# A change to a kernel

A Trainium2 kernel in raw Bass. Each change is traced through the code before it is run; then its result is given, and at the end why.

## The inputs

From the reference program:

~~~python
D_MODEL = 1024
BATCH = 1
SEQ = 512
DEPTH = 2
N_MIXERS = 2
D_FF = 4 * D_MODEL
NORM_EPS = 1e-6
GLA_HEADS = 4
GLA_DK = D_MODEL // 2 // GLA_HEADS
GLA_DV = D_MODEL // GLA_HEADS
GLA_GATE_RANK = 16
GLA_TAU = 16.0
GLA_CHUNK = 64
GLA_IN = 2 * GLA_HEADS * GLA_DK + 2 * D_MODEL + GLA_GATE_RANK
DIFF_HEADS = 8
DIFF_DH = D_MODEL // DIFF_HEADS // 2
DIFF_DV = 2 * DIFF_DH
DIFF_IN = 3 * D_MODEL
ROPE_THETA = 500000.0
ROPE_DIM = DIFF_DH // 4
Q_BLOCK = 128
N_GLA = (DEPTH + 1) // 2
N_DIFF = DEPTH // 2
DEPTH_2 = 1
CHUNK = 64
A_HEADS = 4
A_HEAD_DIM = 128
A_WIDTH = A_HEADS * A_HEAD_DIM
A_KV_RANK = 128
IDX_HEADS = 8
IDX_DIM = 64
TOPK_MAX = 256
B_HEADS = 4
B_KEY_DIM = 128
B_VAL_DIM = 128
B_WIDTH = B_HEADS * B_VAL_DIM
B_FORGET = B_HEADS * B_KEY_DIM
D_MIX = A_WIDTH + B_WIDTH
REL_BUCKETS = 32
REL_MAX_DIST = 256
DEEPNORM_ALPHA = (2.0 * DEPTH_2) ** 0.25
DEEPNORM_BETA = (8.0 * DEPTH_2) ** -0.25
LN_EPS = 1e-5
RMS_EPS = 1e-6
_drawn_inputs = setup_inputs
def setup_inputs(seed=0):
    out = dict(first_inputs(seed))
    for name, value in second_inputs(seed + 1).items():
        if name != "x":
            out[name + "_2"] = value
    return out
def setup_inputs(seed=0):
    import zlib
    import numpy as np
    out = dict(_drawn_inputs(seed))
    spreads = {}
    factors = {'gla_b_a': 4.622,
     'gla_b_r': 8.0,
     'gla_norm_g': 5.562,
     'diff_subln_g': 5.791,
     'w_uk_2': 3.377,
     'kv_norm_g_2': 8.0,
     'rel_bias_2': 8.0,
     'lb_logits_2': 5.344,
     'hgrn_norm_g_2': 5.994,
     'ln_b_2': 2.869}
    for name, (base, spread) in spreads.items():
        noise = np.random.default_rng([zlib.crc32(name.encode()), seed]).standard_normal(out[name].shape)
        drawn = base * np.exp(spread * noise) if base else spread * noise
        out[name] = __import__('jax').numpy.asarray(drawn.astype(out[name].dtype))
    for name, factor in factors.items():
        out[name] = (out[name] * factor).astype(out[name].dtype)
    return out
~~~

## The kernel

This version passes the check below. Parts that the changes do not touch are left out, as marked.

~~~python
import math
from contextlib import ExitStack
import numpy as np
import concourse.bass as bass
from concourse import mybir
F = mybir.dt.float32
R = mybir.dt.float32r
I32 = mybir.dt.int32
U32 = mybir.dt.uint32
ALU = mybir.AluOpType
ACT = mybir.ActivationFunctionType
AX = mybir.AxisListType
P = 128
T = 512
EPS = 1e-6
LN_EPS = 1e-5
LAMBDA_INIT = 0.8 - 0.6 * math.exp(-0.3)
ALPHA = 2.0 ** 0.25
# ... lines 19 to 26 left out
VEC = {"n00": (0, 8), "n01": (8, 8), "n10": (16, 8), "n11": (24, 8), "fin": (32, 8),
       "ada_b": (40, 96), "b_a": (136, 4), "b_r": (140, 8), "gla_g": (148, 2), "sub_g": (150, 1),
       "kv_g": (151, 1), "hg_g": (152, 4), "lb": (156, 8)}
NVEC = 164
CON = {"scan": (0, 512), "lev": (512, 7 * 128), "ident": (1408, 128), "tri": (1536, 128),
       "adm": (1664, 128), "cau": (1792, 128), "freq": (1920, 1)}
NCON = 1921
# ... lines 34 to 44 left out
class Signals:
# ... lines 46 to 58 left out
    def done(self, name, *key):
        stage = self.STAGES.get(name.split("_")[0])
        of = f"{stage}_{self.engine}" if stage else name
        self.order += 1
        return self.count_up(of, name, key, 1, self.engine, self.order)
    def landed(self, name, *key):
        return self.count_up("dma_" + name, name, key, 16, "", 0)
# ... lines 66 to 70 left out
    def at(self, name, *key):
        return (name, key) + self.table.get((name, key), ("", 0, "", 0))
# ... lines 73 to 78 left out
    def wait_ge(self, *events):
        if not self.real:
            return
        for name, key, of, value, engine, order in events:
            assert value > 0, (name, key)
            if value <= self.value.get(of, 0) or engine and order <= self.order.get(engine, 0):
                continue
            self.op.wait_ge(self.sig.sem(of), value)
            self.value[of] = value
            if engine:
                self.order[engine] = order
# ... lines 90 to 94 left out
    def take(self, key, *ends):
        i = self.n % len(self.bufs)
        self.n += 1
        self.place[key] = i
        before, self.ends[i] = self.ends.get(i, self.first), ends
        return self.bufs[i], [self.sig.at(*e) for e in before]
    def buf(self, key):
        return self.bufs[self.place.get(key, 0)]
# ... lines 103 to 126 left out
HALF = (slice(0, T // 2), slice(T // 2, T))
# ... lines 128 to 158 left out
ADA_TILES = [(0, 8 * a + j) for j in range(8) for a in (1, 0)] + [(t // 48, t % 48) for t in range(16, 96)]
# ... lines 160 to 172 left out
def build(nc, D, out):
    ctx = ExitStack()
    with ctx:
        sig = Signals(lambda n: ctx.enter_context(nc.semaphore(n)))
        at, done, landed = sig.at, sig.done, sig.landed
        def sb(name, shape, dt=F, c=ctx):
            return c.enter_context(nc.sbuf_tensor("sb_" + name, shape, dt))
        X = sb("X", [P, 8, T])
        Hh, Hl = sb("Hh", [P, 8, T], R), sb("Hl", [P, 8, T], R)
        Oh, Ol = sb("Oh", [P, 8, T], R), sb("Ol", [P, 8, T], R)
        with ExitStack() as place:
            Wh = sb("Wh", [P, 4, 8, 128], R, place)
        sb("three_of_Wh", [P, 3072])
        CB = sb("CB", [P, 1024])
        with ExitStack() as place:
            Wl = sb("Wl", [P, 4, 8, 128], R, place)
        sb("three_of_Wl", [P, 3072])
        con = sb("con", [P, NCON])
        RAW = sb("RAW", [P, 3, 1024])
        vec = sb("vec", [P, NVEC])
        ones = sb("ones", [P, 128])
# ... lines 194 to 199 stand in the diff
        SSQ = sb("SSQ", [P, T])
        RS = sb("RS", [P, T])
        TMA = sb("TMA", [P, 5, T])
        TMD = sb("TMD", [P, 2, T])
        hgs = sb("hgs", [P, 4])
        lst, lmv = sb("lst", [P, 4, 12]), sb("lmv", [P, 4, 4])
        PS = ctx.enter_context(nc.psum_tensor("PS", [P, 8, T], F))
        ada_ctx, gla_ctx, diff_ctx, third_ctx, later_ctx = (ExitStack() for _ in range(5))
        ARW = sb("ARW", [P, 3, 1024], c=ada_ctx)
        with gla_ctx:
            qd, ki, ksT, sct = (sb(n, [P, 2, T], c=gla_ctx) for n in ("qd", "ki", "ksT", "sct"))
            gvT, rg = sb("vT", [P, 2, 4, 256], c=gla_ctx), sb("rg", [P, 2, 2, T], c=gla_ctx)
            GS = sb("S", [P, 7, 256], c=gla_ctx)
            EX = sb("EX", [P, 2, 3, T], c=gla_ctx)
            gdec = sb("dec", [P, 4, 8], c=gla_ctx)
            al = sb("al", [16, T], c=gla_ctx)
            wa2 = sb("wa2", [16, T], c=gla_ctx)
# ... lines 217 to 222 left out
        with diff_ctx:
            dvT = sb("dvT", [P, 3, 4, 128], c=diff_ctx)
            RC, RSn = sb("ropec", [P, T], c=diff_ctx), sb("ropes", [P, T], c=diff_ctx)
            QK = sb("QK", [P, 2, 2, T], c=diff_ctx)
            WK = sb("WK", [P, 16, T], c=diff_ctx)
            dst = sb("st", [P, 8, 8], c=diff_ctx)
            lamb = sb("lamb", [P, 256], c=diff_ctx)
            lam2 = sb("lam2", [P, 8], c=diff_ctx)
            posi = sb("posi", [P, T], I32, c=diff_ctx)
        OV = lambda x, n: x[:, 2 * n:2 * n + 2, :].rearrange("p a (c m) -> p (a c) m", m=128)
# ... lines 233 to 238 stand in the diff
        exf = EX[:].rearrange("p a b t -> p (a b t)")
        AW += [exf[:, 1024 * n:1024 * n + 1024] for n in range(3)] + [GS[:].rearrange("p n v -> p (n v)")[:, 0:1024]]
        ada_ctx.close()
        SEL = sb("SEL", [P, 1152])
        MKP = sb("MK", [P, 1280])
        MK = [MKP[:, 64 * i * (i + 1):64 * (i + 1) * (i + 2)] for i in range(4)]
        cT, ctok = sb("cT", [P, T]), sb("ctok", [P, 4, 128])
        with later_ctx:
            WH, WL = (w + [sb(n, [P, 8, 128], R, later_ctx)[:]] for w, n in ((WH, "W4h"), (WL, "W4l")))
        WH += [Wh[:, 3]] + [OV(Hh, n) for n in range(4)]
        WL += [Wl[:, 3]] + [OV(Hl, n) for n in range(4)]
        K, Q, Bc, SH, vT = (sb(n, [P, 4, T]) for n in ("K2", "Q2", "B2", "SH", "vT2"))
        FB = sb("FB", [P, 6, T])
# ... lines 252 to 256 left out
        scr = nc.dram_tensor("scr", (4, 128, 640), F, kind="Internal").ap()
        XN = lambda i, j, s: TD.buf(("xn", i, s, j // 2))[:, HALF[j % 2]]
        rows_bank = lambda i, f: [PS[:, 1, :], G456.buf(("out", 0, 1)), PS[:, 0, :], PS[:, 7, :], G456.buf(("out", 2, 0)),
                                  TB.buf(("out", 2, 1)), G456.buf(("out", 3, 0)), TB.buf(("out", 3, 1))][2 * i + f]
        bank = lambda b: TB.buf(("turns", b)) if BANK[b] == "turns" else PS[:, BANK[b], :]
        ada_buf = lambda s: s % 11 if s < 16 else (s - 16) % 3
# ... lines 263 to 265 left out
        SCORES = lambda h, i: PS[:, 5:7, 0:256] if (h, i) == (7, 1) else {
# ... lines 267 to 272 left out
        TA = Ring(sig, [TMA[:, i, :] for i in range(5)])
        TD = Ring(sig, [TMD[:, i, :] for i in range(2)], ("cact",))
        TP = Ring(sig, [TMD[:, i, :] for i in range(2)], ("c_t",))
        LAT, LSQ = TMD[:, 0, :], TMD[:, 1, :]
        WA = Ring(sig, [WK[:, i, :] for i in range(13)])
# ... lines 278 to 285 left out
        V = lambda n, j=0, k=1: vec[:, VEC[n][0] + j:VEC[n][0] + j + k]
        C = lambda n: con[:, CON[n][0]:CON[n][0] + CON[n][1]]
        ident = C("ident")
# ... lines 289 to 296 left out
        TOK = [slice(i * 128, (i + 1) * 128) for i in range(4)]
# ... lines 298 to 304 left out
        AB = [(SC[:, 0, :], MOD[:, 0, 0:8], 0, 0), (SC[:, 1, :], MOD[:, 0, 24:32], 0, 1),
# ... lines 306 to 318 left out
        where = {"iq": D["in_iq"], "c": D["in_c"], "qa": D["in_q"], "ga": D["in_ag"], "q": D["in_b"], "f": D["in_b"][4:8],
                 "i": D["in_b"][8:12], "gb": D["in_b"][12:16]}
        PLAN += [(D["in_ik"], 72) if n == "ik" else (where[n][j], 128) for n, j in ORDER_2]
        PLAN += [(D["wo_2"][slot_of(TWO_WO + j) if j < 3 else j], 128) for j in range(8)]
        def sync_program(e):
            def weights(b):
                if b >= BLOCKS:
                    return
                src, m = PLAN[b]
                if b >= FIRST:
                    e.wait_ge(at("w_lo", raw_before(b)))
                e.op.dma_start(RAWS[raw_of(b)][:, 0:8 * m], src).then_inc(*landed(f"raw{raw_of(b)}", b))
            def ada(s):
                if s >= 11:
                    e.wait_ge(at("mod", *ADA_TILES[ada_before(s)]))
                e.op.dma_start(AW[ada_buf(s)], D["ada"][ADA_TILES[s]]).then_inc(*landed(f"ada{ada_buf(s)}", s))
            def slot(b):
                weights(b + 3)
                if b in ADA_AT:
                    ada(ADA_AT[b])
            def bias_table(h):
# ... lines 340 to 346 stand in the diff
                if n == 1:
                    e.op.dma_start(vec[:], D["vec"]).then_inc(*landed("vec"))
            for j in range(8):
                ada(2 * j)
                ada(2 * j + 1)
# ... lines 352 to 358 stand in the diff
            e.op.dma_start(relb[:], D["rel"]).then_inc(*landed("rel"))
            for b in range(FIRST, FIRST + 3):
                weights(b)
            for b in range(FIRST, MLP0):
                slot(b)
            e.wait_ge(at("proj", MLP0 - 1), at("o_lo", GLA_WO, 7))
            e.op.dma_start(posi[:], D["pos"].to_broadcast([P, T])).then_inc(*landed("pos"))
            e.op.dma_start(lamb[:], D["lam"].to_broadcast([P, 256])).then_inc(*landed("lam"))
            for b in range(MLP0, DIFF):
                slot(b)
            e.wait_ge(at("mod", 1, 47))
            e.op.dma_start(hot, D["hot"]).then_inc(*landed("hot"))
# ... lines 371 to 373 left out
            e.op.dma_start(wuk[:], D["w_uk"].rearrange("p (h r) -> p h r", h=4)).then_inc(*landed("wuk"))
            e.op.dma_start(wuv[:], D["w_uv"].rearrange("p (h r) -> p h r", h=4)).then_inc(*landed("wuv"))
            for b in range(MLP1, TWO):
                if MLP1 + 8 <= b < MLP1 + 13:
                    h = b - MLP1 - 8
                    e.wait_ge(at("rel_copy", h))
                    if h < 4:
                        e.op.dma_start(scr[h][:, 0:512], TA.buf(("rel", h))).then_inc(*landed(f"scr{h}", h))
                    else:
                        e.op.dma_start(scr.rearrange("h p n -> p h n")[:, :, 512:640],
                                       four(TA.buf(("rel", h)))).then_inc(*landed(f"scr{h}", h))
                slot(b)
            for n in range(30):
                if n == 4:
                    e.wait_ge(at("ik_row"))
                    e.op.dma_start(ik[64:128, :], ik[0:64, :]).then_inc(*landed("ik"))
# ... lines 390 to 404 left out
            for n, to in enumerate((LNG, LNB)):
                ap = D["ln"]
                e.op.dma_start(to, bass.AP(tensor=ap.tensor, offset=ap.offset + n * 1024,
                                           ap=[[0, 128], [1, 1024]])).then_inc(*landed("ln", n))
            for b in range(TWO_WO + 2, BLOCKS):
                slot(b)
            for i in range(4):
                for f in range(2):
                    fs = slice(f * T, (f + 1) * T)
                    e.wait_ge(at("y", i, f))
                    e.op.dma_start(out[TOK[i], fs], Y[i][:, fs]).then_inc(*landed("out", i, f))
            e.wait_ge(at("out", 3, 1))
        def pe_program(e):
            mm = e.op.matmul
            def open_block(b):
                e.wait_ge(at("w_hi", b))
# ... lines 421 to 425 left out
            def add_k(b, k, rhs, first, last):
# ... lines 427 to 431 left out
                ins = mm(to[0:m, :], WL[si][:, k, 0:m], hi[:, k, :], start=False, stop=last)
                if last:
                    ins.then_inc(*done("proj", b))
            def add_half(b, k, rhs, s):
                hi, lo = rhs
                si, to, ts = slot_of(b), half(b, s), HALF[s]
                mm(to, WH[si][:, k, :], hi[:, k, ts], start=k == 0, stop=False)
                mm(to, WH[si][:, k, :], lo[:, k, ts], start=False, stop=False)
                e.wait_ge(at("w_lo", b))
                ins = mm(to, WL[si][:, k, :], hi[:, k, ts], start=False, stop=k == 7)
                if k == 7 and s:
                    ins.then_inc(*done("proj", b))
                elif k == 7 and b in SPLIT:
                    ins.then_inc(*done("half", b))
# ... lines 446 to 456 left out
            def first_three(b0, i):
# ... lines 458 to 461 left out
                for s in range(2):
                    for k in range(6 if s else 8):
# ... lines 464 to 466 left out
                        e.wait_ge(at("h_lo", i, k, s))
                        for b in three:
                            add_half(b, k, (Hh, Hl), s)
                for b in three:
                    for k in (6, 7):
                        e.wait_ge(at("h_lo", i, k, 1))
# ... lines 473 to 477 left out
            def turned(to, src, n=4):
                for i in range(n):
                    ins = e.op.transpose(to[:, i * 128:(i + 1) * 128], src[:, i * 128:(i + 1) * 128], ident)
                return ins
            def stat_bank(i, s):
                to, free = TB.take(("stat", i, s), ("rstd", i, s))
                e.wait_ge(*free)
            def stat_most(i, s):
                e.wait_ge(at("ssq", i, 6))
                mm(TB.buf(("stat", i, s))[:, HALF[s]], ones[:], SSQ[:, HALF[s]], start=True, stop=False)
            def stat(i, s):
                e.wait_ge(at("sq", i, 7, s))
                mm(TB.buf(("stat", i, s))[:, HALF[s]], ones[:], RS[:, HALF[s]], start=False,
                   stop=True).then_inc(*done("stat", i, s))
            def sum_over_rows(key, src, ready, banks=TB):
                to, free = banks.take(key, ("rows_ln", key))
                e.wait_ge(ready, *free)
                mm(to, ones[:], src, start=True, stop=True).then_inc(*done("rows", key))
# ... lines 496 to 524 stand in the diff
                mm(to, wa2[:, h * 128:(h + 1) * 128], al[:], start=True, stop=True).then_inc(*done("z", h))
            def gla_scores(h):
                b = h % 2
                to, free = TB.take(("gsc", h), ("g_sct", h))
                e.wait_ge(at("evac_d", GLA + 6 * h + 2), at("evac_d", GLA + 6 * h + 3), *free)
                for t in range(4):
                    ts = slice(t * 128, (t + 1) * 128)
                    ins = mm(to[:, ts], ki[:, b, ts], qd[:, b, ts], start=True, stop=True)
                ins.then_inc(*done("g_sc", h))
            def gla_states(h, n0):
                b = h % 2
# ... lines 536 to 538 left out
                for par in range(2):
                    e.wait_ge(*free[par])
                    lo = 64 * par
                    for n in [n for n in ns if n % 2 == par]:
                        w = (n - n0) // 2 * 256
                        ins = mm(to[par][:, w:w + 256], four(ksT[:, b, :])[lo:lo + 64, n // 2, :],
                                 gvT[:, b][lo:lo + 64, n // 2, :], start=True, stop=True)
                    ins.then_inc(*done("g_kv", h, n0, par))
            def gla_out(h):
# ... lines 548 to 553 left out
                for v in range(2):
                    vs = slice(v * 128, (v + 1) * 128)
                    for t in range(4):
                        to = PS[:, 6 + v, t * 128:(t + 1) * 128]
                        mm(to, gvT[:, b, t, vs], sct[:, b, t * 128:(t + 1) * 128], start=True, stop=False)
                        for n in (2 * t, 2 * t + 1):
                            if n > 0:
                                u = 64 * (n % 2)
                                ins = mm(to[:, u:u + 64], GS[:, n - 1, vs], qd[:, b, n * 64:(n + 1) * 64],
                                         start=False, stop=n % 2 == 1)
                ins.then_inc(*done("g_o", h))
            def gla_tick(n):
                for kind, a, step in due(GLA_TASKS, n):
                    if kind == "v":
                        to, free = TB.take(("gv",) + a, ("g_v",) + a)
                        e.wait_ge(at("evac_a", GLA + 6 * a[0] + a[1]), at("con"), *free)
                        turned(to, TA.buf(("gv",) + a)).then_inc(*done("g_vt", *a))
                    elif kind == "ks":
                        to, free = TB.take(("gk", a), ("g_ks", a))
                        e.wait_ge(at("g_kst", a), *free)
                        turned(to, TD.buf(("kst", a))).then_inc(*done("g_kt", a))
# ... lines 575 to 627 left out
            def diff_scores(h, *blocks):
                e.wait_ge(at("d_rope", h, 0), at("d_rope", h, 1))
                for i in blocks:
# ... lines 631 to 637 left out
                    for m in range(2):
                        r = slice(64 * m, 64 * m + 64)
                        ins = mm(SCORES(h, i)[:, m, :], QK[r, b, 0, i * 128:(i + 1) * 128], QK[r, b, 1, 0:L], start=True,
                                 stop=True)
                ins.then_inc(*done("d_sc", h, blocks[-1]))
            def diff_turn(h, *blocks):
# ... lines 644 to 646 left out
                for i in blocks:
                    e.wait_ge(at("d_p", h, i))
                    ins = turned(to[:, 384:] if i == 0 else to, WA.buf(("p1", h, i)), i + 1)
                ins.then_inc(*done("d_pt", h, blocks[0]))
            def diff_weigh(h, i):
# ... lines 652 to 655 left out
                for s in range(i + 1):
                    ins = mm(PS[:, 7, i * 128:(i + 1) * 128], dvT[:, h % 3, s, :], src[:, s * 128:(s + 1) * 128],
# ... lines 658 to 739 left out
            def rel_bias(b):
                h = b - MLP1 - 3
                if 0 <= h <= 4:
                    to, free = TB.take(("rel", h), ("rel_copy", h))
                    e.wait_ge(at("rel_rep"), at("hot"), *free)
                    if h < 4:
                        ins = mm(to, rb[:, h, :], hot[:, 0:512], start=True, stop=True)
                    else:
                        for n in range(4):
                            ins = mm(to[:, n * 128:(n + 1) * 128], rb[:, n, :], hot[:, 512:640], start=True, stop=True)
                    ins.then_inc(*done("rel_pe", h))
            mlp(MLP1, 3, rel_bias)
            def index_scores(i, heads):
                L = 128 * (i + 1)
# ... lines 754 to 759 left out
            def index_step(step):
                if step == 1:
                    to, free = TB.take("iw", ("iwt",))
                    e.wait_ge(at("evac_a", TWO + 4), *free)
                    for i in range(4):
                        ins = e.op.transpose(to[:, i * 8:(i + 1) * 8], FB[64:72, 1, i * 128:(i + 1) * 128],
# ... lines 766 to 768 left out
            def level(h, lv):
# ... lines 770 to 776 left out
                for t in range(4):
                    ts = slice(t * 128, (t + 1) * 128)
                    ins = mm(to[:, ts], left[:, ts], right[:, ts], start=True, stop=True)
                ins.then_inc(*done("r_lev", h, lv))
            def rec_step(h, step):
# ... lines 782 to 795 left out
                elif step == 7:
                    to, free = zip(*(G456.take(("rst", h, par), ("r_copy", h, par)) for par in range(2)))
                    e.wait_ge(at("r_ks", h), at("i_v", h))
                    for par in range(2):
                        e.wait_ge(*free[par])
                        lo = 64 * par
                        for n in [n for n in range(7) if n % 2 == par]:
                            ins = mm(to[par][:, n // 2 * 128:(n // 2 + 1) * 128],
# ... lines 804 to 806 left out
                elif step == 8:
# ... lines 808 to 810 left out
                    for t in range(4):
                        to = PS[:, 7, t * 128:(t + 1) * 128]
                        mm(to, four(vT[:, h, :])[:, t, :], SH[:, h, t * 128:(t + 1) * 128], start=True, stop=False)
                        for n in (2 * t, 2 * t + 1):
                            if n > 0:
# ... lines 816 to 820 left out
                                ins = mm(to[:, u:u + 64], S2[:, n - 1, :], Q[:, h, n * 64:(n + 1) * 64],
# ... lines 822 to 825 left out
            def att_logits(h, *blocks):
                for i in blocks:
                    L = 128 * (i + 1)
# ... lines 829 to 833 left out
                    ins = mm(to[:, 0:L], K[:, h, i * 128:(i + 1) * 128], cT[:, 0:L], start=True, stop=True)
# ... lines 835 to 840 left out
            def att_weigh(h, i):
# ... lines 842 to 846 left out
                for s in range(i + 1):
                    ins = mm(PS[:, 7, i * 128:(i + 1) * 128], ctok[:, s, :],
# ... lines 849 to 917 left out
            def rows_low(i, f, k, last):
                to, (_, wl) = rows_bank(i, f), rows_weights(f, k)
                e.wait_ge(*(at("w_lo", b) for b in range(TWO_WO + 4 * f, TWO_WO + 4 * f + 4)))
                ins = mm(four(to), Oh[:, k, TOK[i]], wl, start=False, stop=last, skip_group_check=True)
# ... lines 922 to 944 left out
        def act_program(e):
            act = e.op.activation
            def w_hi(b):
                if b >= BLOCKS:
                    return
                m = block_size(b)
                e.wait_ge(at(f"raw{raw_of(b)}", b))
                if b > TWO_WO + 3:
                    e.wait_ge(at("proj", TWO_WO - 1))
                elif b == TWO_WO + 3:
                    e.wait_ge(at("r_o", 3))
                elif b == DIFF_WO + 3:
                    e.wait_ge(at("d_sc", 7, 1))
                elif b >= FIRST and b not in THIRD:
                    e.wait_ge(at("proj", SLOT_BEFORE[b]))
                act(WH[slot_of(b)][:, :, 0:m], RAWS[raw_of(b)][:, 0:8 * m].rearrange("p (k m) -> p k m", k=8),
                    ACT.Copy).then_inc(*done("w_hi", b))
# ... lines 962 to 964 left out
            def square(i, j):
                e.wait_ge(at("evac_d", SPLIT[i - 1] - 7 + j))
                if j == 0:
                    e.wait_ge(at("stat", i - 1, 1) if i > 1 else at("stat", 0, 7))
                    act(SSQ[:], X[:, 0, :], ACT.Square).then_inc(*done("sq", i, 0))
# ... lines 970 to 973 left out
            def square_last(i, s):
                e.wait_ge(at("evac_d", SPLIT[i - 1], s), at("h_lo", i - 1, 7, 1) if i > 1 else at("h_lo", 0, 7))
                act(RS[:, HALF[s]], X[:, 7, HALF[s]], ACT.Square).then_inc(*done("sq", i, 7, s))
            def rstd(src, ready, to, key, eps=0):
                e.wait_ge(ready, at("eps"))
                act(to, src, ACT.Ln, scale=1.0 / 1024, bias=epsb[:, eps:eps + 1]).then_inc(*done("rln", *key))
                e.wait_ge(at("rln", *key))
                act(to, to, ACT.Exp, scale=-0.5).then_inc(*done("rstd", *key))
            def rstd_half(i, s):
                rstd(TB.buf(("stat", i, s))[:, HALF[s]], at("stat", i, s), RS[:, HALF[s]], (i, s))
            def rows_rstd(key, to, n, *signal, banks=TB):
                e.wait_ge(at("rows", key))
                act(to, banks.buf(key), ACT.Ln, scale=1.0 / n, bias=epsb[:, 0:1]).then_inc(*done("rows_ln", key))
                e.wait_ge(at("rows_ln", key))
                act(to, to, ACT.Exp, scale=-0.5).then_inc(*done(*signal))
            def h_tile(j):
# ... lines 990 to 999 stand in the diff
            def h_high(i, j, s):
                e.wait_ge(at("xn", i, j, s), at("proj", H_FREE[i]))
                to = Hh[:, j, HALF[s]]
                if i == 4:
                    act(to, X[:, j, HALF[s]], ACT.Copy).then_inc(*done("h_hi", i, j, s))
                else:
                    A, Bc_, layer, which = AB[i]
                    e.wait_ge(at("mod", layer, 24 * which + j))
                    act(to, XN(i, j, s), ACT.Identity, bias=Bc_[:, j:j + 1]).then_inc(*done("h_hi", i, j, s))
            def border(i):
# ... lines 1010 to 1029 left out
            def copied(b, key, *ends, scale=1.0):
                to, free = TA.take(key, *ends)
                e.wait_ge(at("proj", b), *free)
                act(to, bank(b), ACT.Copy, scale=scale).then_inc(*done("evac_a", b))
            def silu_exp(b, key, ends, bias=0.0):
                to, free = TA.take(key, ends)
                e.wait_ge(at("proj", b), *free)
                act(to, bank(b), ACT.Exp, scale=-1.0, bias=bias).then_inc(*done("s_exp", b))
            def silu_inverse(b, key):
                s = TA.buf(key)
                e.wait_ge(at("s_one", b))
                act(s, s, ACT.Ln).then_inc(*done("s_ln", b))
# ... lines 1042 to 1070 stand in the diff
                act(a1, Z(h), ACT.Abs, bias=V("b_a", h)).then_inc(*done("g_abs", h))
                e.wait_ge(at("g_abs", h))
                act(a1, a1, ACT.Exp, scale=-1.0).then_inc(*done("g_e", h))
                e.wait_ge(at("g_e", h))
                act(a1, a1, ACT.Ln, bias=1.0).then_inc(*done("g_ln", h))
            def gates_then(h):
                a1, a2 = TA.buf(("ga1", h)), TD.buf(("ga2", h))
                EB, EN, EK = (EX[:, h % 2, i, :] for i in range(3))
                e.wait_ge(at("g_scan", h))
                if h > 1:
                    e.wait_ge(at("evac_d", GLA + 6 * (h - 2) + 3), at("g_dec", h - 2))
                act(EB, a1, ACT.Exp, scale=1.0 / 16).then_inc(*done("g_eb", h))
                act(EN, a1, ACT.Exp, scale=-1.0 / 16).then_inc(*done("g_en", h))
                e.wait_ge(at("g_td", h))
                act(EK, a2, ACT.Exp, scale=-1.0 / 16).then_inc(*done("g_ek", h))
# ... lines 1086 to 1088 left out
            def gla_tick(n):
                for kind, a, step in due(GLA_TASKS, n):
# ... lines 1091 to 1104 left out
                    elif kind == "head" and step == 3:
                        for v in range(2):
                            to, free = TA.take(("gs", a, v), *([("g_y", a, 1)] if v == 0 else [("o_lo", GLA_WO, 2 * a)]))
                            e.wait_ge(at("g_o", a), *free)
                            act(to, PS[:, 6 + v, :], ACT.Square).then_inc(*done("g_sq", a, v))
# ... lines 1110 to 1113 left out
            def gla_evac(b):
# ... lines 1115 to 1117 left out
                elif j > 3:
# ... lines 1119 to 1121 left out
                    act(rg[:, h % 2, v, :], bank(b), ACT.Identity, bias=V("b_r", 2 * h + v)).then_inc(*done("evac_a", b))
# ... lines 1123 to 1205 left out
            def diff_copy(h, i):
                to, free = WA.take(("pT", h, i), ("d_o", h, i))
                L = 256 if i == 1 else T
# ... lines 1209 to 1282 left out
            def index_relu(i, heads):
                L = 128 * (i + 1)
                for e8 in heads:
                    to, free = IX.take(("ix", i, e8), ("ix_add", i, e8))
                    e.wait_ge(at("ix", i, e8), *free)
                    act(to[:, 0:L], G456.buf(("ix", i, e8))[:, 0:L], ACT.Relu,
                        scale=0.125).then_inc(*done("ix_relu", i, e8))
# ... lines 1290 to 1372 left out
            def two_tick(n):
                for kind, a, step in due(TWO_TASKS, n):
# ... lines 1375 to 1381 left out
                    elif kind == "f":
# ... lines 1383 to 1386 left out
                        act(to, TA.buf(("f", a)), ACT.Ln, scale=oml[:, a:a + 1],
                            bias=lb[:, a:a + 1]).then_inc(*done("f_ln", a))
# ... lines 1389 to 1456 left out
            for i in range(4):
                e.wait_ge(at("ln_mv", i))
                act(lmv[:, i, 2:3], lmv[:, i, 1:2], ACT.Ln, bias=epsb[:, 1:2]).then_inc(*done("rln", 5, i))
                e.wait_ge(at("rln", 5, i))
                act(lmv[:, i, 3:4], lmv[:, i, 2:3], ACT.Exp, scale=-0.5).then_inc(*done("rstd", 5, i))
        def dve_program(e):
            tt, ts, stt = e.op.tensor_tensor, e.op.tensor_scalar, e.op.scalar_tensor_tensor
            def w_lo(b):
                if b >= BLOCKS:
                    return
                m = block_size(b)
                e.wait_ge(at("w_hi", b))
                si = slot_of(b)
                tt(WL[si][:, :, 0:m], RAWS[raw_of(b)][:, 0:8 * m].rearrange("p (k m) -> p k m", k=8),
                   WH[si][:, :, 0:m].bitcast(F), ALU.subtract).then_inc(*done("w_lo", b))
            def ada(s):
                layer, t = ADA_TILES[s]
                w, col = AW[ada_buf(s)], MOD[:, layer, t:t + 1]
                e.wait_ge(at(f"ada{ada_buf(s)}", s), at("cact"))
                e.op.tensor_tensor_reduce(w, w, CB[:], 1.0, V("ada_b", layer * 48 + t), ALU.mult, ALU.add,
                                          col).then_inc(*done("mod", layer, t))
                which, j = divmod(t, 24)
                if j == 15 and s > 16:
                    e.wait_ge(at("mod", layer, t))
                    stt(SC[:, layer * 2 + which, :], MOD[:, layer, t - 7:t + 1], 1.0, V(f"n{layer}{which}", 0, 8), ALU.add,
                        ALU.mult).then_inc(*done("scm", layer, which))
            def w_next(b):
                for n in NEXT_WEIGHTS.get(b, ()):
                    w_lo(n)
            def slot(b):
                w_next(b)
# ... lines 1488 to 1499 stand in the diff
                if i == 4:
                    stt(x, x, V("fin", j), r, ALU.mult, ALU.mult).then_inc(*done("xn", i, j, s))
                    return
                A, Bc_, layer, which = AB[i]
                if j % 2 == 0:
                    to, free = TD.take(("xn", i, s, j // 2), ("h_lo", i, j + 1, s))
                    e.wait_ge(*free)
                e.wait_ge(at("scm", layer, which))
                stt(XN(i, j, s), x, A[:, j:j + 1], r, ALU.mult, ALU.mult).then_inc(*done("xn", i, j, s))
            def h_low(i, j, s):
                to, hi = Hl[:, j, HALF[s]], Hh[:, j, HALF[s]].bitcast(F)
                e.wait_ge(at("h_hi", i, j, s))
                if i == 4:
                    tt(to, X[:, j, HALF[s]], hi, ALU.subtract).then_inc(*done("h_lo", i, j, s))
                else:
                    stt(to, XN(i, j, s), AB[i][1][:, j:j + 1], hi, ALU.add, ALU.subtract).then_inc(*done("h_lo", i, j, s))
# ... lines 1516 to 1528 left out
            def residual(first, b, j):
                layer, t = gate_mod[first]
                e.wait_ge(at("proj", b), at("mod", layer, t + j))
                stt(X[:, j, :], bank(b), gates_of[first][:, j:j + 1], X[:, j, :], ALU.mult,
                    ALU.add).then_inc(*done("evac_d", b))
            def residual_half(first, b, s):
                layer, t = gate_mod[first]
                x = X[:, 7, HALF[s]]
                e.wait_ge(at("proj", b) if s else at("half", b), at("mod", layer, t + 7))
                stt(x, half(b, s), gates_of[first][:, 7:8], x, ALU.mult, ALU.add).then_inc(*done("evac_d", b, s))
            def o_lo(stage, k, src, before=None):
                e.wait_ge(at("o_hi", stage, k))
                tt(Ol[:, k, :], src, Oh[:, k, :].bitcast(F), ALU.subtract).then_inc(*done("o_lo", stage, k))
            def one_more(b, key):
# ... lines 1543 to 1576 stand in the diff
                ts(a2, Z(h), V("b_a", h), 0.0, ALU.add, ALU.min).then_inc(*done("g_min", h))
            def gates_then(h):
                a1, a2 = TA.buf(("ga1", h)), TD.buf(("ga2", h))
                e.wait_ge(at("g_min", h), at("g_ln", h))
                tt(a2, a2, a1, ALU.subtract).then_inc(*done("g_log", h))
                e.wait_ge(at("g_log", h), at("con"))
                e.op.tensor_tensor_scan(a1, C("scan"), a2, 0.0, ALU.mult, ALU.add).then_inc(*done("g_scan", h))
                e.wait_ge(at("g_scan", h))
                tt(chunks(a2), chunks(a1), chunks(a1)[:, :, 63:64].to_broadcast([P, 8, 64]),
                   ALU.subtract).then_inc(*done("g_td", h))
                e.wait_ge(at("g_eb", h))
                e.op.tensor_copy(gdec[:, h, :], chunks(EX[:, h % 2, 0, :])[:, :, 63]).then_inc(*done("g_dec", h))
            def gla_states(h, n0):
                for n in range(n0, min(n0 + 4, 7)):
# ... lines 1591 to 1596 left out
                    else:
                        e.wait_ge(at("g_state", h, n - 1), at("g_dec", h))
                        stt(GS[:, n, :], GS[:, n - 1, :], gdec[:, h, n:n + 1], src, ALU.mult,
                            ALU.add).then_inc(*done("g_state", h, n))
            def gla_norm(h):
# ... lines 1602 to 1605 left out
                for v in range(2):
                    stt(on[v], PS[:, 6 + v, :], V("gla_g", v), s1, ALU.mult, ALU.mult).then_inc(*done("g_x", h, v))
# ... lines 1608 to 1838 left out
            def index_add(i, heads):
                L = 128 * (i + 1)
# ... lines 1841 to 1899 left out
            def att_logits(h, *blocks):
                for i in blocks:
                    L = 128 * (i + 1)
# ... lines 1903 to 2013 left out
        def pool_program(e):
# ... lines 2015 to 2050 left out
            def rec_step(h, step):
# ... lines 2052 to 2059 left out
                elif step == 4:
# ... lines 2061 to 2064 left out
                    tt(chunks(b1), b3, b3[:, :, 63:64].to_broadcast([P, 8, 64]), ALU.subtract).then_inc(*done("r_tl", h))
# ... lines 2066 to 2069 left out
                elif step == 7:
                    d, free = TP.take(("ds", h), ("r_state", h, 6))
                    e.wait_ge(at("r_copy", h, 1), at("r_dec", h), *free)
                    for n in range(1, 7):
# ... lines 2074 to 2078 left out
                        tt(S2[:, n, :], d[:, 0:128], S2[:, n, :], ALU.add).then_inc(*done("r_state", h, n))
# ... lines 2080 to 2092 left out
def shape_constants():
    con = np.zeros((P, NCON), np.float32)
# ... lines 2095 to 2107 left out
    put("freq", np.where(p < 16, np.where(p < 8, -inv[p % 8], inv[p % 8]), 0.0).astype(np.float32)[:, None])
    rel = np.arange(640) - 511
    n = np.abs(rel)
    nf = np.maximum(n, 1).astype(np.float32)
    large = 8 + (np.log(nf / np.float32(8)) / np.float32(math.log(32.0)) * np.float32(8)).astype(np.int32)
    buck = np.where(rel > 0, 16, 0) + np.where(n < 8, n, np.minimum(large, 15))
    hot = (np.arange(32)[:, None] == buck[None, :]).astype(np.float32)
    return con, hot
def tiles(w, cols=128):
    w = np.ascontiguousarray(w)
    n = w.shape[1] // cols
    return np.ascontiguousarray(w.reshape(8, P, n, cols).transpose(2, 1, 0, 3)).reshape(n, P, 8 * cols)
def layout(i):
    col = lambda v: np.ascontiguousarray(v).reshape(-1, P).T
    a = {k: np.asarray(v) for k, v in i.items()}
    con, hot = shape_constants()
    parts = [a["norm_g"][0, 0], a["norm_g"][0, 1], a["norm_g"][1, 0], a["norm_g"][1, 1], a["final_g"],
             a["ada_b"], a["gla_b_a"], a["gla_b_r"], a["gla_norm_g"], a["diff_subln_g"], a["kv_norm_g_2"],
             a["hgrn_norm_g_2"], a["lb_logits_2"]]
    d = {"con": con, "hot": hot, "vec": np.ascontiguousarray(np.concatenate([col(v) for v in parts], axis=1))}
# ... lines 2128 to 2134 stand in the diff
    d["w_a2"] = np.ascontiguousarray(a["gla_w_a2"][0])
    d["gla_wo"] = tiles(a["gla_w_o"][0])
    for l in range(2):
        d[f"w1_{l}"] = tiles(a["mlp_w1"][l])
        d[f"w2_{l}"] = np.concatenate([tiles(a["mlp_w2"][l][r * 1024:(r + 1) * 1024]) for r in range(4)])
    d["diff_in"] = tiles(a["diff_w_in"][0])
    d["diff_wo"] = tiles(a["diff_w_o"][0])
    d["lam"] = np.ascontiguousarray(a["diff_lambda"][0].reshape(1, 256))
    w = a["w_in_2"][0]
    d["in_q"] = tiles(w[:, 0:512])
# ... lines 2145 to 2149 left out
    d["w_uk"] = np.ascontiguousarray(a["w_uk_2"][0].transpose(1, 0, 2)).reshape(P, 512)
    d["w_uv"] = np.ascontiguousarray(a["w_uv_2"][0].transpose(1, 0, 2)).reshape(P, 512)
    d["rel"] = np.ascontiguousarray(a["rel_bias_2"])
    d["wo_2"] = tiles(a["w_o_2"][0])
    d["ln"] = np.concatenate([a["ln_g_2"], a["ln_b_2"]])
    return d
def kernel(**inputs):
# ... lines 2157 to 2160 left out
    D = {k: nc.dram_tensor(k, v.shape, mybir.dt.from_np(v.dtype), kind="ExternalInput").ap() for k, v in arrays.items()}
# ... lines 2162 to 2165 left out
~~~

## The check

Each version is built for the chip and then run in the instruction-level simulator with its race detector on. The run must end, and the outputs must be finite and agree with the reference within bounds. A version can fail by a data race, a semaphore race, a deadlock, NaN or inf, wrong values, a read of memory that it has not written, or a refusal by the build. The simulator fills memory that was never written with NaN and refuses most reads of bytes that still belong to an earlier tile.

## Change 1, to the kernel above

~~~diff
--- before.py
+++ after.py
@@ -194,6 +194,7 @@
         MOD = sb("MOD", [P, 2, 48])
         SC = sb("SC", [P, 4, 8])
         nbr = sb("nbr", [P, 8])
+        c8 = sb("c8", [P, 2, 8])
         epsb = sb("epsb", [P, 2])
         relb = sb("relb", [32, 4])
         rb = sb("rb", [32, 4, 128])
@@ -233,6 +234,7 @@
         WH = [Wh[:, n] for n in range(3)] + [OV(Oh, n) for n in range(4)] + [W3h[:], W5h[:]]
         WL = [Wl[:, n] for n in range(3)] + [OV(Ol, n) for n in range(4)] + [W3l[:], W5l[:]]
         CPS = PS[:, 0:2, :].rearrange("p a t -> p (a t)")
+        MV = lambda s: PS[:, 5 if s < 2 else 1, s % 2:s % 2 + 1]
         flat = lambda x: x.rearrange("p a t -> p (a t)")
         RAWS = [RAW[:, n, :] for n in range(3)] + [flat(x[:]) for x in (qd, ki, ksT, sct)]
         AW = [ARW[:, n, :] for n in range(3)] + [flat(x) for n in range(2) for x in (gvT[:, n], rg[:, n])]
@@ -340,7 +342,8 @@
                 ap = scr[h]
                 skew = bass.AP(tensor=ap.tensor, offset=ap.offset + 127, ap=[[639, 128], [1, 512]])
                 e.op.dma_start(TBIAS[h], skew).then_inc(*landed(f"bias{h}", h))
-            e.op.dma_start(CB[0:1, :], D["c"]).then_inc(*landed("c"))
+            e.op.dma_start(c8[:, 0, :], D["c8"]).then_inc(*landed("c"))
+            e.op.dma_start(RS[:, 0:128], D["con"][:, CON["ident"][0]:CON["ident"][0] + 128]).then_inc(*landed("eye"))
             xT = D["xT"].rearrange("(c p) t -> p c t", p=P)
             for n in range(4):
                 e.op.dma_start(X[:, 2 * n:2 * n + 2, :], xT[:, 2 * n:2 * n + 2, :]).then_inc(*landed(f"x{n}", n))
@@ -352,7 +355,9 @@
                 if j == 0:
                     weights(1)
                     weights(0)
-                if j < 5:
+                elif j == 1:
+                    weights(2)
+                if 0 < j < 5:
                     weights(j + 2)
             e.op.dma_start(wa2[:], D["w_a2"]).then_inc(*landed("wa2"))
             e.op.dma_start(con[:], D["con"]).then_inc(*landed("con"))
@@ -496,29 +501,39 @@
             def busy(n):
                 for _ in range(n):
                     mm(PS[:, 6, 0:128], ones[:], ones[:], start=True, stop=True)
+            def mod_first(s):
+                e.wait_ge(at(f"ada{ada_buf(s)}", s), at("c_silu"))
+                for k in range(8):
+                    ins = mm(MV(s), AW[ada_buf(s)][:, k * 128:(k + 1) * 128], c8[:, 0, k:k + 1], start=k == 0, stop=k == 7)
+                ins.then_inc(*done("mv", s))
             e.wait_ge(at("one"))
             busy(8)
-            e.wait_ge(at("c"))
+            e.wait_ge(at("c_diag"))
             for n in range(2):
-                ins = mm(PS[:, n, :], ones[0:1, :], CB[0:1, n * T:(n + 1) * T], start=True, stop=True)
+                ins = mm(PS[:, n, :], ones[:], TMD[:, n, :], start=True, stop=True)
             ins.then_inc(*done("c_row"))
-            busy(8)
             for j in range(8):
                 e.wait_ge(at("sq", 0, j))
                 mm(PS[:, 7, :], ones[:], TA.buf(("sq", 0, j)), start=j == 0, stop=j == 7).then_inc(*done("stat", 0, j))
-            busy(16)
+            mod_first(0)
+            mod_first(1)
+            e.wait_ge(at("cact"))
+            mod_first(2)
+            busy(2)
             for j in range(8):
                 e.wait_ge(at("h_lo", 0, j))
                 for b in (0, 1, 2, 6, 3, 4, 5):
                     if b < j + 2 or b == 2 and j == 0:
                         if j == 0:
+                            if b == 2:
+                                mod_first(3)
                             open_block(b)
                         add_k(b, j, (Hh, Hl), j == 0, j == 7)
                 if 0 < j < 5:
                     open_block(j + 2)
                     for k in range(j + 1):
                         add_k(j + 2, k, (Hh, Hl), k == 0, False)
-                busy({0: 10, 1: 4}.get(j, 0))
+                busy({0: 4, 1: 4}.get(j, 0))
             def gla_gates(h):
                 to, free = TB.take(("z", h), ("g_min", h)) if h else (Z(0), [at("rstd", 0)])
                 e.wait_ge(at("wa2"), at("evac_a", 0), *free)
@@ -990,10 +1005,13 @@
                 A, Bc_, layer, which = AB[0]
                 src = TD.buf(("xn", 0, j))
                 e.wait_ge(at("mod", 0, j))
-                act(A[:, j:j + 1], MOD[:, 0, 8 + j:9 + j], ACT.Identity, scale=V("n00", j),
-                    bias=V("n00", j)).then_inc(*done("sca", j))
+                if j > 1:
+                    act(A[:, j:j + 1], MOD[:, 0, 8 + j:9 + j], ACT.Identity, scale=V("n00", j),
+                        bias=V("n00", j)).then_inc(*done("sca", j))
                 e.wait_ge(at("sca", j), at("xn", 0, j))
                 act(Hh[:, j, :], src, ACT.Identity, scale=A[:, j:j + 1], bias=Bc_[:, j:j + 1]).then_inc(*done("h_hi", 0, j))
+                if j < 2:
+                    return
                 to, free = TA.take(("hf", 0, j), ("h_lo", 0, j))
                 e.wait_ge(*free)
                 act(to, src, ACT.Identity, scale=A[:, j:j + 1], bias=Bc_[:, j:j + 1]).then_inc(*done("h_f", 0, j))
@@ -1042,29 +1060,30 @@
                 e.wait_ge(at("s_ln", b))
                 act(s, s, ACT.Exp, scale=-1.0).then_inc(*done("s_inv", b))
             e.op.preload_act_table_set("natural_log_exp_and_others")
-            e.wait_ge(at("vec"))
-            cs = TMD[:].rearrange("p a t -> p (a t)")
+            cs = c8[:, 1, :]
             def square_first(j):
                 to, free = TA.take(("sq", 0, j), ("stat", 0, j))
                 e.wait_ge(at(f"x{j // 2}", j // 2), *free)
                 act(to, X[:, j, :], ACT.Square).then_inc(*done("sq", 0, j))
-            e.wait_ge(at("c_row"))
-            act(cs, CPS, ACT.Exp, scale=-1.0).then_inc(*done("c_exp"))
-            square_first(0)
-            square_first(1)
+            e.wait_ge(at("c"))
+            act(cs, c8[:, 0, :], ACT.Exp, scale=-1.0).then_inc(*done("c_exp"))
             e.wait_ge(at("c_one"))
             act(cs, cs, ACT.Ln).then_inc(*done("c_ln"))
             e.wait_ge(at("c_ln"))
             act(cs, cs, ACT.Exp, scale=-1.0).then_inc(*done("c_inv"))
-            for j in range(2, 8):
+            for j in range(8):
                 square_first(j)
+            e.wait_ge(at("c_diag"))
+            rstd(PS[:, 7, :], at("stat", 0, 7), RS[:], (0,))
             w_hi(1)
             w_hi(0)
-            rstd(PS[:, 7, :], at("stat", 0, 7), RS[:], (0,))
+            e.wait_ge(at("vec"))
             for j in range(8):
                 h_tile(j)
-                if j < 5:
-                    w_hi(j + 2)
+                if j == 0:
+                    w_hi(2)
+                if j < 4:
+                    w_hi(j + 3)
             def gates_first(h):
                 a1, free = TA.take(("ga1", h), ("g_en", h), ("g_td", h))
                 e.wait_ge(at("z", h), *free)
@@ -1488,12 +1507,14 @@
                 if b in ADA_AT:
                     ada(ADA_AT[b])
             def x_norm_first(j):
-                to, free = TD.take(("xn", 0, j), ("h_f", 0, j))
+                to, free = TD.take(("xn", 0, j), ("h_f", 0, j), ("h_hi", 0, j))
                 e.wait_ge(at("rstd", 0), *free)
                 tt(to, X[:, j, :], RS[:], ALU.mult).then_inc(*done("xn", 0, j))
             def h_low_first(j):
                 e.wait_ge(at("h_f", 0, j))
-                tt(Hl[:, j, :], TA.buf(("hf", 0, j)), Hh[:, j, :].bitcast(F), ALU.subtract).then_inc(*done("h_lo", 0, j))
+                if j < 2:
+                    e.wait_ge(at("h_hi", 0, j))
+                tt(Hl[:, j, :], TA.buf(("hf", 0, j)) if j > 1 else SSQ[:], Hh[:, j, :].bitcast(F), ALU.subtract).then_inc(*done("h_lo", 0, j))
             def x_norm(i, j, s):
                 x, r = X[:, j, HALF[s]], RS[:, HALF[s]]
                 e.wait_ge(at("rstd", i, s))
@@ -1543,34 +1564,61 @@
                 s = TA.buf(key)
                 e.wait_ge(at("s_exp", b))
                 ts(s, s, 1e18, 1.0, ALU.min, ALU.add).then_inc(*done("s_one", b))
-            cs = TMD[:].rearrange("p a t -> p (a t)")
+            def mod_first(s):
+                layer, t = ADA_TILES[s]
+                e.wait_ge(at("mv", s | 1), at("vec"))
+                ts(MOD[:, layer, t:t + 1], MV(s), V("ada_b", t), None, ALU.add).then_inc(*done("mod", layer, t))
+            def h_first(j):
+                A, Bc_, layer, which = AB[0]
+                e.wait_ge(at("mod", 0, j))
+                ts(A[:, j:j + 1], MOD[:, 0, 8 + j:9 + j], 1.0, V("n00", j), ALU.add, ALU.mult).then_inc(*done("sca", j))
+                e.wait_ge(at("sca", j), at("xn", 0, j))
+                if j:
+                    e.wait_ge(at("h_lo", 0, j - 1))
+                ts(SSQ[:], TD.buf(("xn", 0, j)), A[:, j:j + 1], Bc_[:, j:j + 1], ALU.mult, ALU.add).then_inc(*done("h_f", 0, j))
+            cs = c8[:, 1, :]
             e.op.memset(ones[:], 1.0).then_inc(*done("one"))
+            e.op.memset(epsb[:, 0:1], EPS)
+            e.op.memset(epsb[:, 1:2], LN_EPS / ALPHA ** 2).then_inc(*done("eps"))
             e.wait_ge(at("c_exp"))
             ts(cs, cs, 1e18, 1.0, ALU.min, ALU.add).then_inc(*done("c_one"))
             e.wait_ge(at("c_inv"))
-            tt(CB[:], CPS, cs, ALU.mult).then_inc(*done("cact"))
+            tt(c8[:, 0, :], c8[:, 0, :], cs, ALU.mult).then_inc(*done("c_silu"))
+            e.wait_ge(at("c_silu"), at("eye"))
+            tt(TMD[:].rearrange("p a (c q) -> p (a c) q", q=128), RS[:, 0:128].unsqueeze(1).to_broadcast([P, 8, 128]),
+               c8[:, 0, :].unsqueeze(2).to_broadcast([P, 8, 128]), ALU.mult).then_inc(*done("c_diag"))
+            e.wait_ge(at("c_row"))
+            e.op.tensor_copy(CB[:], CPS).then_inc(*done("cact"))
             e.wait_ge(at("vec"))
             ts(nbr[:], V("b_r", 0, 8), -1.0, None, ALU.mult).then_inc(*done("nbr"))
-            e.op.memset(epsb[:, 0:1], EPS)
-            e.op.memset(epsb[:, 1:2], LN_EPS / ALPHA ** 2).then_inc(*done("eps"))
-            ada(0)
-            ada(1)
+            x_norm_first(0)
+            x_norm_first(1)
+            mod_first(0)
+            mod_first(1)
+            h_first(0)
+            h_low_first(0)
             w_lo(1)
             w_lo(0)
-            ada(2)
-            ada(3)
-            x_norm_first(0)
-            x_norm_first(1)
-            for j in range(8):
-                if j < 6:
-                    ada(2 * j + 4)
+            x_norm_first(2)
+            mod_first(2)
+            w_lo(2)
+            mod_first(3)
+            h_first(1)
+            h_low_first(1)
+            w_lo(3)
+            x_norm_first(3)
+            ada(4)
+            ada(5)
+            for j in range(2, 8):
+                if j < 7:
+                    ada(2 * j + 2)
                 h_low_first(j)
                 if j < 6:
                     x_norm_first(j + 2)
                 if j < 5:
                     w_lo(j + 2)
-                if j < 6:
-                    ada(2 * j + 5)
+                if j < 7:
+                    ada(2 * j + 3)
             def gates_first(h):
                 a2, free = TD.take(("ga2", h), ("g_ek", h))
                 e.wait_ge(at("g_abs", h), *free)
@@ -2128,7 +2176,10 @@
     d["xT"] = np.ascontiguousarray(a["x"][0].T)
     d["pos"] = np.ascontiguousarray(a["positions"])
     d["ada"] = np.ascontiguousarray(a["ada_w"].transpose(0, 2, 1)).reshape(2, 48, P, 1024)
-    d["c"] = np.ascontiguousarray(a["c"])
+    for j in range(2):
+        for t in (8 + j, j):
+            d["ada"][0, t] = d["ada"][0, t].reshape(P, 8, P).transpose(2, 1, 0).reshape(P, 1024)
+    d["c8"] = np.ascontiguousarray(a["c"].reshape(8, P).T)
     g = a["gla_w_in"][0]
     d["gla_in"] = tiles(g[:, :3072])
     d["w_a"] = tiles(g[:, 3072:], 16)[0]
~~~

### Trace

1. Hunks in order.
- `c8 = sb("c8", [P, 2, 8])`: 64 more bytes per partition.
- `MV(s)`: bank 5 columns 0, 1 for s 0, 1; bank 1 columns 0, 1 for s 2, 3.
- Sync: `c` lands in `c8[:, 0, :]`; new `eye` lands in `RS[:, 0:128]`; weights(2) moves to j == 1.
- PE: new `mod_first`; c_row reads TMD over 128 partitions; fewer busy matmuls.
- ACT `h_tile`: `sca`, `hf` and `h_f` are dropped for j < 2.
- ACT prologue: silu on 8 columns, rstd before w_hi(1), w_hi shifted.
- DVE `x_norm_first`, `h_low_first`: one more slot end; SSQ as source for j < 2.
- DVE prologue: `mod_first`, `h_first`, `c_diag`, `cact`, new order.
- Host: four ada tiles are rearranged; `c8` replaces `c`.

2. Host layout. c8[p, k] = c[128k + p]. A tile [q, 128k + p] goes through reshape(P, 8, P).transpose(2, 1, 0) to [p, k, q]. The PE takes lhsT = `AW[...][:, k*128:(k+1)*128]`, K = p and M = q, with rhs `c8[:, 0, k:k+1]`. The sum over p and k is the right dot product in partition q. ADA_TILES[0..3] are (0,8), (0,0), (0,9), (0,1); the host loop rearranges 8, 0, 9, 1, exactly those. The right side of the assignment is a copy, so overlap does no harm.

3. Row of c. ACT waits for `c`, writes `c8[:, 1]` = exp(-c); DVE adds 1; ACT takes Ln and Exp; DVE multiplies in place after `c_inv`. Then `c_diag` writes TMD[p, 128c + q] = eye[p, q] * c8[p, c], waiting on `c_silu` and `eye`. The all-ones matmul gives silu(c[128c + q]) on every partition, two banks of 512. `tensor_copy(CB, CPS)` waits for `c_row`. The value is the same as before. The inputs are both in SBUF at partition 0, with equal shapes [P, 8, 128].

4. Are RS and TMD free again? The ACT rstd that writes RS waits for `c_diag`, which is the only reader of eye. The TD ring starts from ("cact",), and cact follows c_row, the reader of TMD. Both close. The eps memsets now stand before the silu work, and rstd waits for `eps`.

5. PSUM. CPS uses banks 0 and 1. PE's `mod_first(2)` writes bank 1 after `e.wait_ge(at("cact"))`, so the DVE copy is over. mv 0 and 1 go to bank 5; mod_first on DVE waits for `mv` s | 1, so neither read meets the pair's second write. By the PSUM page of the Trainium skill a `first_mm` matmul clears bits over the bank and not data, and mv 0 has stopped before mv 1 starts, so column 0 survives. Bank 5 is next written by PE only after h_lo(0,0), which DVE issues behind mod_first(0) and mod_first(1).

6. Bank 1 is harder. Between mod_first(2) and mod_first(3) PE runs blocks 0 and 1 for k = 0, and block 2 may start straight after mv 3. If one of blocks 0, 1 or 2 has bank 1, the mv values are overwritten or collide with DVE. BANK is left out. Blocks 3 to 6 open after h_lo(0,1), which follows mod_first(3) on DVE, so they are safe. The point rests on the unseen BANK; nothing printed contradicts it. Busy stays in bank 6 and, within the loop, only at j = 0 and 1, before blocks 4 to 6 open.

7. Is there a cycle? PE: stats 0 to 7, mv 0, mv 1, cact, mv 2, h_lo(0,0), block 0, block 1, mv 3. DVE: xn 0, xn 1 (need rstd), mod 0, mod 1, h_first(0), h_low_first(0) (needs h_hi(0,0)), w_lo(1), w_lo(0), xn 2, then mod_first(2), which waits for mv 3. ACT: rstd, w_hi(1), w_hi(0), h_tile(0), w_hi(2), w_hi(3), h_tile(1). h_hi(0,0) needs mod(0,0), sca 0 and xn 0, all earlier on DVE. The w_lo of blocks 0 and 1 is issued before DVE blocks on mv 3. PE can therefore reach mv 3. h_tile(1) needs mod(0,1) = s 3, which follows. No cycle.

8. Middle and last trips. DVE does ada(4), ada(5), then j = 2 gives 6 and 7, j = 4 gives 10 and 11, j = 6 gives 14 and 15; every tile 4 to 15 once. h_tile(2) needs tile 5, (0,2), done. w_hi goes 1, 0, 2, 3, 4, 5, 6; w_lo goes 1, 0, 2, 3, then 4, 5, 6 at j = 2, 3, 4, each after its w_hi. x_norm goes 0, 1, 2, 3, then 4 to 7. Sync at j = 5 waits for mod of s 0 before ada(11); its PE chain needs x, c, eye and vec, all sent earlier. s 13 waits for mod 2, which needs raw 0 and 1, also sent. At j = 7, s 15 waits for DVE ada(4). All end.

9. TD slots. xn 2 takes the slot of xn 0 and waits for h_f(0,0) and for h_hi(0,0), the ACT reader; h_f on DVE no longer covers h_hi, but h_low_first(0), earlier on DVE, already waits for it. xn 3 takes slot 1 under the same rule. For SSQ, `h_first(1)` waits for h_lo(0,0). ACT squares that write SSQ wait for a much later evac_d.

10. Arithmetic of h. A = (MOD + 1) * n00, h = xn * A + B, hi is from ACT, lo = h - hi. ACT's fused form rounds once and DVE's maybe twice; lo takes up the difference. Mod(0,8) comes before mod(0,0) on DVE, so one wait covers both. The ada_b column t is for layer 0, which all four tiles have.

11. The TA ring now has six hf takes, not eight: hf 2 is take number 8, slot 3, after sq 3. From hf 7 on, each take still has the same take five before it. Physical slots shift by two; only a fixed TMA index in left-out lines would notice.

12. Names from two engines. `sca` and `h_f` come from DVE for j < 2 and from ACT for j > 1. `done` uses a per-engine semaphore only if the name's prefix is in STAGES, else `of = name`. If they have no stage, both engines raise one semaphore, and the numbering could put sca 0 behind ACT's six: a deadlock or a semaphore race. STAGES and count_up are left out, so this cannot be closed; it is the main doubt.

13. Space grows by 64 bytes, and several allocations are left out, so the total cannot be formed.

14. Weighing. Printed lines close data flow, order and values. Two open points rest on unseen tables: BANK for blocks 0 to 2, and the stages of `sca` and `h_f`. The riskiest new access is TMD reuse by xn 2 while ACT reads xn 0, closed by the wait for h_hi(0,0) in `h_low_first`, which `("h_hi", 0, j)` in the TD ends repeats. The forecast is a pass, with a hang through shared counts as the likeliest failure.

Verdict before the run: it passes the check (chance of passing: 64 in 100).

### Result

The version deadlocked.

~~~text
DeadlockException: Deadlock detected!
simulate(): machine quiescent with 14 timeline(s) still parked — deadlock:
  Core 0: DVE waits for ACT, ACT waits for DVE.
  Core 0: DVE is stuck at I-10568 (TensorScalarPtr, kernel.py:1578): sca (Sem167) is 1 and must be >= 7. ACT I-8450 (Activation, kernel.py:1009) would add 1, but comes 6 instructions after I-8439, where ACT is stuck; 6 more instructions would add to it.
  Core 0: ACT is stuck at I-8439 (Activation, kernel.py:1012): sca (Sem167) is 1 and must be >= 7. DVE I-10581 (TensorScalarPtr, kernel.py:1574) would add 1, 
~~~

## Trying a fix

Step 12 named this doubt. DVE (line 1578) and ACT (line 1012) both need `sca` >= 7 with the count at 1: ACT's six signals for j > 1 hold 1 to 6, DVE's two hold 7 and 8. `h_f` has the same split, so its DVE signals are moved too.

~~~diff
--- before.py
+++ after.py
@@ -1009,5 +1009,5 @@
                     act(A[:, j:j + 1], MOD[:, 0, 8 + j:9 + j], ACT.Identity, scale=V("n00", j),
                         bias=V("n00", j)).then_inc(*done("sca", j))
-                e.wait_ge(at("sca", j), at("xn", 0, j))
+                e.wait_ge(at("sca", j) if j > 1 else at("mod", "sca", j), at("xn", 0, j))
                 act(Hh[:, j, :], src, ACT.Identity, scale=A[:, j:j + 1], bias=Bc_[:, j:j + 1]).then_inc(*done("h_hi", 0, j))
                 if j < 2:
@@ -1508,9 +1508,9 @@
                     ada(ADA_AT[b])
             def x_norm_first(j):
-                to, free = TD.take(("xn", 0, j), ("h_f", 0, j), ("h_hi", 0, j))
+                to, free = TD.take(("xn", 0, j), ("h_f", 0, j) if j > 1 else ("mod", "h_f", j), ("h_hi", 0, j))
                 e.wait_ge(at("rstd", 0), *free)
                 tt(to, X[:, j, :], RS[:], ALU.mult).then_inc(*done("xn", 0, j))
             def h_low_first(j):
-                e.wait_ge(at("h_f", 0, j))
+                e.wait_ge(at("h_f", 0, j) if j > 1 else at("mod", "h_f", j))
                 if j < 2:
                     e.wait_ge(at("h_hi", 0, j))
@@ -1572,9 +1572,9 @@
                 A, Bc_, layer, which = AB[0]
                 e.wait_ge(at("mod", 0, j))
-                ts(A[:, j:j + 1], MOD[:, 0, 8 + j:9 + j], 1.0, V("n00", j), ALU.add, ALU.mult).then_inc(*done("sca", j))
-                e.wait_ge(at("sca", j), at("xn", 0, j))
+                ts(A[:, j:j + 1], MOD[:, 0, 8 + j:9 + j], 1.0, V("n00", j), ALU.add, ALU.mult).then_inc(*done("mod", "sca", j))
+                e.wait_ge(at("mod", "sca", j), at("xn", 0, j))
                 if j:
                     e.wait_ge(at("h_lo", 0, j - 1))
-                ts(SSQ[:], TD.buf(("xn", 0, j)), A[:, j:j + 1], Bc_[:, j:j + 1], ALU.mult, ALU.add).then_inc(*done("h_f", 0, j))
+                ts(SSQ[:], TD.buf(("xn", 0, j)), A[:, j:j + 1], Bc_[:, j:j + 1], ALU.mult, ALU.add).then_inc(*done("mod", "h_f", j))
             cs = c8[:, 1, :]
             e.op.memset(ones[:], 1.0).then_inc(*done("one"))
~~~

Each count now has one signalling engine: ACT keeps `sca` and `h_f` for j > 1, and DVE's four early signals join `mod`, which every printed line raises on DVE in program order. Their keys are distinct, no semaphore or space is added, and later `mod` values renumber themselves. The remaining risk is a fault the deadlock hid, above all bank 1 of PSUM between `mod_first(2)` and `mod_first(3)`, since `BANK` is left out. Chance of passing: 77 in 100.

The patched version passed the check.

The pass confirms that the split of `sca` was the deadlock. The `h_f` hunks were not run alone, and whether that name shared one count rests on `STAGES`, left out. The patch cures the fault: producers, readers and their order stay, and no overlap or part of the change is given up. DVE's 8 for its second signal rests on the left-out `count_up`. The patched version was not run on a chip.

## Why change 1 failed

The rule comes from `done`: a name whose prefix is not in `STAGES` gets `of = name`, one count for all engines. Its values follow the order in which the programs are written, `act_program` before `dve_program`. Before the change ACT alone raised `sca` and `h_f`.

A chip would hang too (not run): the instructions left to raise `sca` all stand behind the two waits, and the Trainium skill's page on debugging hangs lists unsatisfiable semaphore waits as a cause.

The trace in hindsight. Step 7 went wrong. It said "h_hi(0,0) needs mod(0,0), sca 0 and xn 0, all earlier on DVE" and concluded "PE can therefore reach mv 3" and "No cycle", treating a wait on `sca` 0 as met once that instruction ran. The wait is for a count, and nobody worked out the value. Step 8's "All end" fails with it. Step 9 read the wait on h_f(0,0) in the same way; whether that count was shared too depends on `STAGES`, which is left out.

Step 12 then found the real mechanism, even "behind ACT's six", but did not compare the resulting target with the one increment that could precede the wait. It needed `sca` to have no stage and `count_up` to number in program order; both are left out, and the message bears both out for `sca`. Step 14 ranked that hang only as the likeliest failure of a forecast pass, and its claim that the printed lines close the order was false.

The other doubt, BANK in step 6, concerns lines that the patched version keeps unchanged, and it passed the check. That settles nothing about a chip.

To carry over. When a change moves some signals of a counted name to a second engine, compute each wait's target from the order in which the programs number their signals, and compare it with the increments that can really precede the wait.
